# A change to a kernel

A Trainium2 kernel in raw Bass for eight cores. Each change is traced through the code before it is run; then its result is given, and at the end why.

## The inputs

From the reference program:

~~~python
D_MODEL = 1024
BATCH = 32
SEQ = 2048
DEPTH = 1
EPS = 1e-6
NEG = -1e30
D_FF = 2816
MLA_HEADS = 8
Q_LORA = 256
KV_LORA = 128
QK_NOPE = 64
QK_ROPE = 32
V_HEAD = 64
ROPE_THETA = 10000.0
Q_BLOCK = 128
SWA_HEADS = 8
SWA_KV_HEADS = 2
SWA_HEAD_DIM = 64
WINDOW = 128
REL_BUCKETS = 32
REL_MAX_DIST = 128
MLA_OUT = MLA_HEADS * V_HEAD
SWA_OUT = SWA_HEADS * SWA_HEAD_DIM
D_MIX = MLA_OUT + SWA_OUT
IN_WIDTHS = (Q_LORA, KV_LORA + QK_ROPE, SWA_HEADS * SWA_HEAD_DIM,
             SWA_KV_HEADS * SWA_HEAD_DIM, SWA_KV_HEADS * SWA_HEAD_DIM)
D_IN = sum(IN_WIDTHS)
IN_SPLITS = tuple(int(s) for s in np.cumsum(IN_WIDTHS)[:-1])
kernel_name = "hymba_mla_swa_macaron_t5"
def setup_inputs(seed: int = 0) -> dict:
    key = jax.random.key(seed)
    ks = iter(jax.random.split(key, 32))
    L = DEPTH
    def w(shape, fan_in):
        return jax.random.normal(next(ks), shape, jnp.float32) * fan_in ** -0.5
    def gain(shape):
        return 1.0 + 0.02 * jax.random.normal(next(ks), shape, jnp.float32)
    return {
        "x": jax.random.normal(next(ks), (BATCH, SEQ, D_MODEL), jnp.float32),
        "g_ffn1": gain((L, D_MODEL)),
        "w_ffn1_gate": w((L, D_MODEL, D_FF), D_MODEL),
        "w_ffn1_up": w((L, D_MODEL, D_FF), D_MODEL),
        "w_ffn1_down": w((L, D_FF, D_MODEL), D_FF),
        "g_mix": gain((L, D_MODEL)),
        "w_in": w((L, D_MODEL, D_IN), D_MODEL),
        "g_q_a": gain((L, Q_LORA)),
        "w_q_b": w((L, Q_LORA, MLA_HEADS * (QK_NOPE + QK_ROPE)), Q_LORA),
        "g_kv_a": gain((L, KV_LORA)),
        "w_kv_b": w((L, KV_LORA, MLA_HEADS * (QK_NOPE + V_HEAD)), KV_LORA),
        "attn_sinks": 0.5 * jax.random.normal(next(ks), (L, SWA_HEADS), jnp.float32),
        "rel_bias": 0.5 * jax.random.normal(next(ks), (REL_BUCKETS, SWA_HEADS), jnp.float32),
        "g_out_mla": gain((L, MLA_OUT)),
        "g_out_swa": gain((L, SWA_OUT)),
        "w_o": w((L, D_MIX, D_MODEL), D_MIX),
        "g_ffn2": gain((L, D_MODEL)),
        "w_ffn2_gate": w((L, D_MODEL, D_FF), D_MODEL),
        "w_ffn2_up": w((L, D_MODEL, D_FF), D_MODEL),
        "w_ffn2_down": w((L, D_FF, D_MODEL), D_FF),
        "g_final": gain((D_MODEL,)),
    }
~~~

## The kernel

This version passes the check below. Parts that the changes do not touch are left out, as marked.

~~~python
import contextlib
import math
import numpy as np
import concourse.bass as bass
import concourse.mybir as mybir
from concourse.bass_utils import run_bass_kernel_spmd
F32 = mybir.dt.float32
BF16 = mybir.dt.bfloat16
I32 = mybir.dt.int32
AF = mybir.ActivationFunctionType
ALU = mybir.AluOpType
D = 1024
S = 2048
DFF = 2816
NFC = DFF // 128
T = 512
NTI = S // T
EPS = 1e-6
NEG = -30000.0
SC_MLA = 96.0 ** -0.5
SC_SWA = 0.125
HCH = 12
HALVES = ((0, 12, 0, 0), (12, 10, 1, 0))
QUARTERS = ((0, 6, 0, 0), (6, 6, 0, 6), (12, 5, 1, 0), (17, 5, 1, 5))
NA = 4
NB = 3
NM = 3
NMP = 21
M_COLS = {3: 640, 5: 640, 11: 512}
NHS = 3
FG = 2
MARG = {0: 45.0, 1: 30.0}
MAGIC = 1597463007.0
D_POOL = 1.25
MM = 0.2185
LAT = {"pe": 0.33, "act": 0.22, "dve": 0.18, "pool": 0.3}
SLACK_M = 0.6
SLACK_E = 0.2
LEAD_E = 10.0
DMA_BW = 300e3
DMA_FIX = 2.2
# ... lines 42 to 45 left out
    def __init__(self):
        self.ops = []
        self.last_w = {}
        self.readers = {}
        self.vt = 0.0
        self.m = None
        self.slack = 0.0
# ... lines 53 to 79 left out
    def op(self, eng, reads, writes, fn, dur, vt=None):
        o = Op()
        o.eng, o.reads, o.writes, o.fn, o.dur = eng, tuple(reads), tuple(writes), fn, dur
        o.vt = self.vt if vt is None else vt
        o.m = self.m
        o.kind = "op"
        o.nbytes = 0
        o.slack = self.slack if eng == "pe" else 0.0
        return self._add(o, o.reads, o.writes)
    def dma(self, eng, sem, reads, writes, out, in_, nbytes, vt=None, slack=0.0):
        o = Op()
        sem = sem + "_" + eng
        o.eng, o.reads, o.writes = eng, tuple(reads), tuple(writes)
        o.args = (sem, out, in_)
        o.dur = 0.42 if eng in ("sp", "act") else 0.9
        o.vt = self.vt if vt is None else vt
        o.m = self.m
        o.kind = "dma"
        o.nbytes = nbytes
        o.slack = slack
        return self._add(o, o.reads, o.writes + (("dsem", sem),))
# ... lines 101 to 165 left out
class Tracker:
    def __init__(self, nc, es):
        self.nc = nc
        self.engs = {"pe": nc.tensor, "act": nc.scalar, "dve": nc.vector, "pool": nc.gpsimd, "sp": nc.sync}
        self.sems = {}
        self.cnt = {}
        for e in ("pe", "act", "dve", "pool"):
            self.sems[e] = es.enter_context(nc.semaphore("sem_" + e))
# ... lines 174 to 179 left out
    def dma_sem(self, name):
        if name not in self.dma_sems:
            self.dma_sems[name] = [self.es.enter_context(self.nc.semaphore("dsem_" + name)), 0]
        return self.dma_sems[name]
    def _wait(self, e, tok):
        name, sem, val = tok
        if name == "pe" and e == "pe":
            return
        if self.seen[e].get(name, 0) >= val:
            return
        self.engs[e].wait_ge(sem, val)
        self.seen[e][name] = val
    def _deps(self, e, reads, writes):
        toks = {}
        def add(tok):
            if tok is None:
                return
            if toks.get(tok[0], (None, None, -1))[2] < tok[2]:
                toks[tok[0]] = tok
        for k in reads:
            add(self.last_w.get(k))
        for k in writes:
            add(self.last_w.get(k))
            for t in self.readers.get(k, {}).values():
                add(t)
        for tok in toks.values():
            self._wait(e, tok)
    def _commit(self, tok, reads, writes):
        for k in reads:
            self.readers.setdefault(k, {})[tok[0]] = tok
        for k in writes:
            self.last_w[k] = tok
            self.readers[k] = {}
    def op(self, e, reads, writes, fn):
        self._deps(e, reads, writes)
        inst = fn()
        self.cnt[e] += 1
        inst.then_inc(self.sems[e], 1)
        self._commit((e, self.sems[e], self.cnt[e]), reads, writes)
    def dma(self, q, semname, reads, writes, out, in_):
        self._deps(q, reads, writes)
        s = self.dma_sem(semname)
        if s[1] > 0:
            self._wait(q, ("d_" + semname, s[0], s[1]))
        inst = self.engs[q].dma_start(out=out, in_=in_)
        s[1] += 16
        inst.then_inc(s[0], 16)
        self._commit(("d_" + semname, s[0], s[1]), reads, writes)
def build_program(NSEQ):
    nc = bass.Bass("TRN2", target_bir_lowering=False)
    NT = NSEQ * NTI
    def din(name, shape, dt=F32):
        return nc.dram_tensor(name, list(shape), dt, kind="ExternalInput").ap()
    def dscr(name, shape, dt=BF16):
        return nc.dram_tensor(name, list(shape), dt, kind="Internal").ap()
    xT = din("xT", [NSEQ, D, S])
    outT = nc.dram_tensor("outT", [NSEQ, D, S], F32, kind="ExternalOutput").ap()
# ... lines 237 to 248 left out
    with contextlib.ExitStack() as es:
        es.enter_context(nc.allow_low_precision("bf16 matmul operands, fp32 accumulation"))
        tr = Tracker(nc, es)
        G = Graph()
        base = (nc.sbuf_base + 63) // 64 * 64
        addr = [base]
        def sb(name, shape, dt, at=None):
            per = 4 if dt in (F32, I32) else 2
            for d in shape[1:]:
                per *= d
            off = addr[0] if at is None else at
            t = nc.alloc_sbuf_tensor_at("sb_" + name, list(shape), dt, offset=off)
            if at is None:
                addr[0] = (addr[0] + per + 31) // 32 * 32
            return t
        def here():
            return addr[0]
        h = [sb(f"h{i}", [128, 8, T], F32) for i in range(NHS)]
        aKT = here()
        KT = sb("KT", [128, NTI, 8, T], BF16)
        aVA = here()
        VA = sb("VA", [128, 16, 8, 65], BF16)
        ksz = sb("ksz", [128, 5, 2, 128], BF16)
        VS = sb("VS", [128, 5, 2, 65], BF16)
        aX = here()
        PT = sb("PT", [128, 8, T], BF16)
        um = sb("um", [128, 8, T], BF16, at=aX)
        aY = here()
        QT = sb("QT", [128, 8, T], BF16)
        uo = sb("uo", [128, 8, T], BF16, at=aY)
        QS = sb("QS", [128, 4, T], BF16)
# ... lines 280 to 293 left out
        trM = sb("trM", [128, 256], BF16, at=aW + 2048)
        u1 = sb("u", [128, 8, T], BF16)
        act1 = sb("act", [128, HCH, T], BF16)
        tb = sb("tb", [128, 2, T], F32)
        slotA = [sb(f"slotA{i}", [128, 2048], BF16) for i in range(NA)]
        slotB = [sb(f"slotB{i}", [128, 1536], BF16) for i in range(NB)]
        aF = here()
        acF = sb("acF", [128, T], F32)
        trF = sb("trF", [128, 128], BF16, at=aF)
        slotM = [sb(f"slotM{i}", [128, 1024], BF16) for i in range(NM)]
        Bb = sb("Bb", [128, 2, 8, 128], F32)
        sqF = sb("sqF", [128, 2, T], BF16)
        sqM = sb("sqM", [128, 2, T], BF16)
        sel = sb("sel", [128, 4, 128], BF16)
        gains = sb("gains", [128, 43], F32)
# ... lines 309 to 324 left out
        PS = [es.enter_context(nc.psum_tensor(f"ps{i}", [128, 512], F32)) for i in range(8)]
        def P(b):
            return ("P", b)
        def hk(n, kc):
            return ("h", n % NHS, kc)
        def ktk(ti, hd):
            return [("KT", ti, hd, 0), ("KT", ti, hd, 1)]
        VAALL = [("VA", kb) for kb in range(16)]
        def d_act(n, ap=0):
            return 0.19 + n * 0.000833 + 0.093 * ap
        def d_dve(n, mode=1):
            return 0.16 + n / 960.0 / mode
        first_deps = {}
        def load_x(n, pieces, q, vt, after=()):
            si, ti = divmod(n, NTI)
            w = 8 // pieces
            for i in range(pieces):
                G.dma(q, f"x{n % NHS}_{i}_{pieces}", after, [hk(n, kc) for kc in range(i * w, (i + 1) * w)],
                      h[n % NHS][:, i * w:(i + 1) * w, :],
                      xT[si, i * w * 128:(i + 1) * w * 128, ti * T:(ti + 1) * T].rearrange("(k p) t -> p k t", p=128),
                      w * 128 * T * 4, vt=vt + i * 0.01, slack=15.0 if n >= 2 else 0.0)
        load_x(0, 8, "sp", -5000)
        G.dma("act", "gn", [], [("gains",)], gains[:], gains_in, 22000, vt=-5000)
        G.dma("pool", "c0", [], [("ident",)], ident[:], cst_in[:, 0:128], 65536, vt=-5000)
        G.dma("pool", "c1", [], [("cmin",)], cmin[:], cst_in[:, 128:256], 65536, vt=-4000)
        for i, v in enumerate((1.0 / 1024, 1.0 / 256, 1.0 / 128)):
            G.op("dve", [], [("onesc", i)], lambda i=i, v=v: nc.vector.memset(onesc[:, i:i + 1], v), 0.1, vt=-5000)
# ... lines 352 to 361 left out
        def newton(a, b, w, tag):
            kk = (tag,)
            x, y, t1_, t2_ = b[:, 0, 0:w], b[:, 3, 0:w], b[:, 1, 0:w], b[:, 2, 0:w]
            G.op("dve", [kk], [kk], lambda: nc.vector.tensor_scalar(
                out=t1_.bitcast(I32), in0=x.bitcast(I32), scalar1=1, scalar2=None,
                op0=ALU.logical_shift_right), 0.12)
            G.op("dve", [kk], [kk], lambda: nc.vector.tensor_scalar(
                out=y.bitcast(I32), in0=t1_.bitcast(I32), scalar1=-1.0, scalar2=MAGIC, op0=ALU.mult,
                op1=ALU.add), 0.12)
            for _ in range(3):
                G.op("dve", [kk], [kk], lambda: nc.vector.tensor_tensor(out=t1_, in0=y, in1=y, op=ALU.mult), 0.12)
                G.op("dve", [kk], [kk], lambda: nc.vector.scalar_tensor_tensor(
                    out=t2_, in0=t1_, scalar=-0.5, in1=x, op0=ALU.mult, op1=ALU.mult), 0.12)
                G.op("dve", [kk], [kk], lambda: nc.vector.scalar_tensor_tensor(
                    out=y, in0=t2_, scalar=1.5, in1=y, op0=ALU.add, op1=ALU.mult), 0.12)
        def eps_in(src, skeys, b, w, tag, scale=1.0):
            G.op("dve", skeys, [(tag,)], lambda: nc.vector.tensor_scalar(
                out=b[:, 0, 0:w], in0=src, scalar1=scale, scalar2=EPS, op0=ALU.mult, op1=ALU.add), 0.12)
        def bcast(nw, nwb, tag, ng, bank, trow, tkeys):
            src = nw[:, 3, 0:4 * ng].rearrange("p (g j) -> p g j", j=4)
            G.op("dve", [(tag,)], [(tag + "b",)], lambda: nc.vector.tensor_copy(
                out=nwb[:, 0:ng, 0:4], in_=src), 0.12)
            G.op("dve", [(tag,), (tag + "b",)], [(tag + "b",)], lambda: nc.vector.tensor_tensor(
                out=nwb[:, 0:ng, 4:8], in0=src, in1=nwb[:, 0:ng, 0:4], op=ALU.subtract), 0.12)
            tp = PS[bank][:].bitcast(BF16)
            def tr4():
                inst = None
                for g in range(ng):
                    inst = nc.tensor.transpose(tp[:, g * 128:(g + 1) * 128], nwb[:, g, :], ident[:])
                return inst
            G.op("pe", [(tag + "b",), ("ident",)], [P(bank)], tr4, ng * 0.06)
            G.op("dve", [P(bank)], tkeys, lambda: nc.vector.tensor_copy(
                out=trow[:, 0:ng * 128], in_=tp[:, 0:ng * 128]), 0.2)
        def spread(trow, tkeys, g, bank):
            def mm():
                inst = None
                for j in range(4):
                    inst = nc.tensor.matmul(PS[bank][:, j * 128:(j + 1) * 128], lhsT=sel[:, j, :],
                                            rhs=trow[:, g * 128:(g + 1) * 128], start=(j == 0), stop=True,
                                            skip_group_check=True)
                return inst
            G.op("pe", tkeys + [("sel",)], [P(bank)], mm, 4 * 0.06)
        assert addr[0] <= nc.sbuf_usable_end, (addr[0], nc.sbuf_usable_end)
        G.op("dve", [], [("sel",)], lambda: nc.vector.memset(sel[:], 0.0), 0.3, vt=-4000)
        G.op("dve", [], [("nwFb",)], lambda: nc.vector.memset(nwFb[:], 0.0), 0.1, vt=-4000)
        G.op("dve", [], [("nwMb",)], lambda: nc.vector.memset(nwMb[:], 0.0), 0.2, vt=60)
        G.op("dve", [("ident",), ("sel",)], [("sel",)], lambda: nc.vector.tensor_tensor(
            out=sel[0:32], in0=ident[0:32, 0:4].unsqueeze(2).to_broadcast([32, 4, 128]),
            in1=ident[0:32, 4:8].unsqueeze(2).to_broadcast([32, 4, 128]), op=ALU.add), 0.7, vt=-3000)
        def stat_mm(sq, s, skey, bank, col, first, last, oc=0):
            def mm():
                inst = None
                for j in range(4):
                    inst = nc.tensor.matmul(PS[bank][:, col + j:col + j + 1], lhsT=sq[:, s, j * 128:(j + 1) * 128],
                                            rhs=onesc[:, oc:oc + 1], start=(first and j == 0), stop=last,
                                            skip_group_check=True)
                return inst
            G.op("pe", [skey, ("onesc", oc)], [P(bank)], mm, 0.14)
        def h_stats(n, sq, skey, acc, akey, bank, direct=False):
            hc = h[n % NHS]
            for c in range(8):
                s = c % 2
                G.op("act", [hk(n, c)], [(skey, s)], lambda c=c, s=s: nc.scalar.activation(
                    out=sq[:, s, :], in_=hc[:, c, :], func=AF.Square), d_act(512))
                if direct:
                    stat_mm(sq, s, (skey, s), bank, 0, c == 0, c == 7)
                elif c == 1:
                    G.op("pool", [(skey, 0), (skey, 1)], akey, lambda: nc.gpsimd.tensor_tensor(
                        out=acc, in0=sq[:, 0, :], in1=sq[:, 1, :], op=ALU.add), D_POOL)
                elif 1 < c < 6:
                    G.op("pool", [(skey, s)] + akey, akey, lambda s=s: nc.gpsimd.tensor_tensor(
                        out=acc, in0=sq[:, s, :], in1=acc, op=ALU.add), D_POOL)
                elif c == 6:
                    G.op("pool", [(skey, 0)] + akey, [(skey, 0)], lambda: nc.gpsimd.tensor_tensor(
                        out=sq[:, 0, :], in0=sq[:, 0, :], in1=acc, op=ALU.add), D_POOL)
                    stat_mm(sq, 0, (skey, 0), bank, 0, True, False)
                elif c == 7:
                    stat_mm(sq, 1, (skey, 1), bank, 0, False, True)
        fpos = [0.0]
        phase_at = {}
        a_cnt = [0]
        b_cnt = [0]
        f_bank = [0]
        f_wide = [3]
        def fbank():
            b = f_bank[0] % f_wide[0]
            f_bank[0] += 1
            return b
        cast_first = [True, True]
        done = set()
        later = []
        lead = [1000.0]
        pn = [0]
        ring_a = [(slotA[i][:], [("A", i)]) for i in range(NA)]
        ring_ak = ring_a + [(slotK[i][:], [k for x in range(4) for k in ktk(i // 2, 4 * (i % 2) + x)])
                            for i in range(4)]
        a_ring = [ring_ak]
        def gu_item(f, c):
            ring = a_ring[0]
            s = a_cnt[0] % len(ring)
            a_cnt[0] += 1
            view, keys = ring[s]
            if cast_first[f] and ("A", c) not in done:
                G.dma("pool", f"A{s}", first_deps.pop(c, []) if f == 0 else [], keys, view, wgu_in[f][c], 1150000,
                      vt=fpos[0] - 30)
                later.append(lambda: G.dma("sp", f"As{s}", keys + [("pace", f, pn[0], c)], [("scrA", f, c)], wgu_s[f][c], view,
                                           524288, vt=fpos[0] - 10))
            else:
                G.dma("sp", f"A{s}", [("scrA", f, c)], keys, view, wgu_s[f][c], 524288, vt=fpos[0] - 25)
            return view, keys
        def d_item(f, grp, dc):
            c_lo, nch, hf, off = grp
            i = hf * 8 + dc
            n = nch * 128
            o = off * 128
            if nch <= 6:
                s = b_cnt[0] % (2 * NB)
                b_cnt[0] += 1
                view = slotB[s // 2][:, (s % 2) * 768:(s % 2) * 768 + n]
                keys = [("B", s // 2, s % 2)]
                parts = [1 if off else 0]
            else:
                b_cnt[0] = (b_cnt[0] + 1) // 2 * 2
                s = b_cnt[0] % (2 * NB)
                b_cnt[0] += 2
                view = slotB[s // 2][:, 0:n]
                keys = [("B", s // 2, 0), ("B", s // 2, 1)]
                parts = [0, 1]
            sk = [("scrB", f, i, p) for p in parts]
            if cast_first[f] and ("B", i) not in done:
                G.dma("pool", f"B{s}", [("pace", f, pn[0], 2 if f == 0 else 0)], keys, view, wd_in[f][i][:, o:o + n], 1123 * n // 2, vt=fpos[0] - 24)
                G.dma("sp", f"Bs{s}", keys, sk, wd_s[f][i][:, o:o + n], view, 256 * n, vt=fpos[0] - 5)
            else:
                G.dma("sp", f"B{s}", sk, keys, view, wd_s[f][i][:, o:o + n], 256 * n, vt=fpos[0] - 20)
            return view, keys
        def pe_f(reads, writes, fn, nmm, vt=None):
            G.op("pe", reads, writes, fn, nmm * MM, vt=fpos[0] if vt is None else vt)
            fpos[0] += nmm * MM
        def pre_u(n, gcol, ub, ukey, vt, direct=False):
            G.vt = vt
            hc = h[n % NHS]
            h_stats(n, sqF, "sqF", acF[:], [("acF",)], 7, direct)
            eps_in(PS[7][:, 0:4], [P(7)], nwF, 4, "nwF")
            newton(None, nwF, 4, "nwF")
            bcast(nwF, nwFb, "nwF", 1, 7, trF, [("acF",)])
            spread(trF, [("acF",)], 0, 7)
            for kc in range(8):
                G.op("dve", [hk(n, kc), P(7), ("gains",)], ukey(kc), lambda kc=kc: nc.vector.scalar_tensor_tensor(
                    out=ub[:, kc, :], in0=hc[:, kc, :], scalar=gains[:, gcol + kc:gcol + kc + 1],
                    in1=PS[7][:], op0=ALU.mult, op1=ALU.mult), d_dve(512))
        def ukey1(kc):
            return [("u", kc)]
        def ukey2(kc):
            return ktk(3, kc)
        def ffn(f, tiles, groups, lag=1, hooks={}):
            items = []
            for g in groups:
                items += [("gu", g, lc) for lc in range(g[1])] + [("d", g, dc) for dc in range(8)]
            slots = {}
            tcount = [0]
            def step(k, n, ub, uk, a0):
                kind, grp, i = items[k]
                f_wide[0] = 7 if len(tiles) > 1 and grp is not groups[-1] else 3
                c_lo, nch = grp[0], grp[1]
                view, keys = slots[k]
                hc = h[n % NHS]
                if kind == "gu":
                    w = view.rearrange("p (a k f) -> p a k f", a=2, k=8)
                    UK = [x for kc in range(8) for x in uk(kc)]
                    gb, ubk = fbank(), fbank()
                    def mm(a, bank, lo, hi):
                        inst = None
                        for kc in range(lo, hi):
                            inst = nc.tensor.matmul(PS[bank][:], lhsT=w[:, a, kc, :], rhs=ub[:, kc, :],
                                                    start=(kc == 0), stop=(kc == 7))
                        return inst
                    if k == 0:
                        for kc in range(8):
                            pe_f(uk(kc) + keys, [P(gb)], lambda kc=kc: nc.tensor.matmul(
                                PS[gb][:], lhsT=w[:, 0, kc, :], rhs=ub[:, kc, :], start=(kc == 0),
                                stop=(kc == 7)), 1)
                    else:
# ... lines 544 to 546 left out
                    tcount[0] += 1
                    dv = fpos[0] - lead[0]
                    ak = [("act", a0 + i)]
                    G.op("act", [P(gb)], [("tb", t)], lambda: nc.scalar.activation(
# ... lines 551 to 553 left out
                    G.op("dve", [("tb", t), P(gb)], [("tb", t)], lambda: nc.vector.scalar_tensor_tensor(
                        out=tb[:, t, :], in0=tb[:, t, :], scalar=1.0, in1=PS[gb][:], op0=ALU.add,
                        op1=ALU.mult), d_dve(512), vt=dv)
                    G.op("dve", [("tb", t), P(ubk)], ak, lambda: nc.vector.tensor_tensor(
# ... lines 558 to 560 left out
                w = view.rearrange("p (f d) -> p f d", d=128)
                bank = fbank()
                def mmd(lo, hi):
                    inst = None
                    for c in range(lo, hi):
                        inst = nc.tensor.matmul(PS[bank][:], lhsT=w[:, c, :], rhs=act1[:, a0 + c, :],
                                                start=(c == 0), stop=(c == nch - 1))
                    return inst
                cuts = (0, nch - 3, nch - 2, nch - 1, nch) if dc == 0 else (0, nch // 2, nch)
                for lo, hi in zip(cuts[:-1], cuts[1:]):
                    pe_f([("act", a0 + c) for c in range(lo, hi)] + keys, [P(bank)],
                         lambda lo=lo, hi=hi: mmd(lo, hi), hi - lo)
                G.op("dve", [P(bank), hk(n, dc)], [hk(n, dc)], lambda: nc.vector.scalar_tensor_tensor(
                    out=hc[:, dc, :], in0=PS[bank][:], scalar=0.25, in1=hc[:, dc, :], op0=ALU.mult,
                    op1=ALU.add), d_dve(512), vt=fpos[0] - lead[0])
            for n, *_ in tiles:
                phase_at.setdefault((f, n, "s"), fpos[0])
            for k in range(len(items) + (lag if len(tiles) > 1 else 0)):
                if k in hooks:
                    hooks[k]()
                if k < len(items):
                    kind, grp, i = items[k]
                    pn[0] = tiles[0][0]
                    slots[k] = gu_item(f, grp[0] + i) if kind == "gu" else d_item(f, grp, i)
                    step(k, *tiles[0])
                    for fn in later:
                        fn()
                    later.clear()
                    phase_at[(f, tiles[0][0], "e")] = fpos[0]
                if len(tiles) > 1 and k >= lag:
                    step(k - lag, *tiles[1])
                    phase_at[(f, tiles[1][0], "e")] = fpos[0]
        def final_out(n, vt, last, wide=4):
            si, ti = divmod(n, NTI)
            G.vt = vt
            hc = h[n % NHS]
            h_stats(n, sqF, "sqF", acF[:], [("acF",)], 7, last)
            eps_in(PS[7][:, 0:4], [P(7)], nwF, 4, "nwF")
            newton(None, nwF, 4, "nwF")
            bcast(nwF, nwFb, "nwF", 1, 7, trF, [("acF",)])
            spread(trF, [("acF",)], 0, 7)
            for kc in range(8):
                G.op("dve", [hk(n, kc), P(7), ("gains",)], [hk(n, kc)],
                     lambda kc=kc: nc.vector.scalar_tensor_tensor(
                         out=hc[:, kc, :], in0=hc[:, kc, :], scalar=gains[:, 24 + kc:25 + kc], in1=PS[7][:],
                         op0=ALU.mult, op1=ALU.mult), d_dve(512))
                w = 1 if last else wide
                if (kc + 1) % w == 0:
                    k0 = kc + 1 - w
                    i = k0 // w
                    G.dma("sp" if last else "pool", f"o{n % NHS}_{i}_{w}", [hk(n, k) for k in range(k0, kc + 1)], [],
                          outT[si, k0 * 128:(kc + 1) * 128, ti * T:(ti + 1) * T].rearrange("(k p) t -> p k t", p=128),
                          hc[:, k0:kc + 1, :], w * 262144)
        m_cnt = [0]
        mb_rr = [0]
        pt_rr = [0]
        m_cast = [True]
        ring_m = [(slotM[i][:], [("M", i)]) for i in range(NM)]
        ring_mk = ring_m + [(KT[:, 1 + i // 4, 2 * (i % 4):2 * (i % 4) + 2, :].rearrange("p a t -> p (a t)"),
                             ktk(1 + i // 4, 2 * (i % 4)) + ktk(1 + i // 4, 2 * (i % 4) + 1)) for i in (0, 1, 2, 3, 6, 7)]
        ring_m1 = ring_m + [(KT[:, 2 + i // 4, 2 * (i % 4):2 * (i % 4) + 2, :].rearrange("p a t -> p (a t)"),
                             ktk(2 + i // 4, 2 * (i % 4)) + ktk(2 + i // 4, 2 * (i % 4) + 1)) for i in range(8)]
        m_tile = [0]
        def m_item(i):
            ring = ring_mk if m_cast[0] else ring_m1 if m_tile[0] == 1 else ring_m
            s = m_cnt[0] % len(ring)
            m_cnt[0] += 1
            view, keys = ring[s]
            n = M_COLS.get(i, 1024)
            view = view[:, 0:n]
            if m_cast[0] and i < 13:
                G.dma("pool", f"Mc{s}", [("pace", 0, 0, 13 + i // 2)], keys, view, wm_in[i][:, 0:n], 562 * n)
                G.dma("sp", f"Ms{s}", keys, [("scrM", i)], wm_s[i][:, 0:n], view, 256 * n)
            else:
# ... lines 635 to 640 left out
                ko = ktk(2, 2 * x) + ktk(2, 2 * x + 1)
                wob = KT[:, 2, 2 * x:2 * x + 2, :].rearrange("p a t -> p (a t)")
                G.dma("sp", f"wof{x}", [], kk, wof[:, x, :], wm_in[13 + dc], 524288, vt=v + 4 * dc - 6)
                G.op("dve", kk + [("gains",)], ko,
                     lambda x=x, wob=wob: nc.vector.tensor_tensor(
                         out=wob.rearrange("p (k f) -> p k f", k=8),
                         in0=wof[:, x, :].rearrange("p (k f) -> p k f", k=8),
                         in1=gains[:, 35:43].unsqueeze(2).to_broadcast([128, 8, 128]), op=ALU.mult), 1.3,
                     vt=v + 4 * dc)
                G.dma("sp", f"wob{x}", ko, [("scrM", 13 + dc)], wm_s[13 + dc], wob, 262144, vt=v + 4 * dc)
        MB = (3, 4, 5, 6)
        SB3 = (3, 4, 5)
        def mbank(pool=MB):
            b = pool[mb_rr[0] % len(pool)]
            mb_rr[0] += 1
            return b
            n = M_COLS.get(i, 1024)
            view = view[:, 0:n]
        UMK = [("X", kc) for kc in range(8)]
        def mixer(n):
            si, ti = divmod(n, NTI)
            hc = h[n % NHS]
            G.m = n
            m_tile[0] = n
            G.slack = SLACK_M if 2 < n < NT - 2 else SLACK_E
            t1, t2 = wt[:, 0, :], wt[:, 1, :]
            W0, W1 = ("W", 0), ("W", 1)
            R = [("R", j) for j in range(4)]
            G.dma("sp", "rope", [("pace", 0, 0, 16)] if n == 0 else [], [R[0], R[1]], rope[:].rearrange("p a t -> p (a t)"), rope_in[ti], 524288)
            bst = mbank()
            h_stats(n, sqM, "sqM", t2, [W1], bst, n < 2 or n >= NT - 2)
            eps_in(PS[bst][:, 0:4], [P(bst)], nwM, 4, "nwM")
            newton(None, nwM, 4, "nwM")
            bcast(nwM, nwMb, "nwM", 1, bst, trM, [W1])
            spread(trM, [W1], 0, bst)
            for kc in range(8):
                G.op("dve", [hk(n, kc), P(bst), ("gains",)], [("X", kc)], lambda kc=kc: nc.vector.scalar_tensor_tensor(
                    out=um[:, kc, :], in0=hc[:, kc, :], scalar=gains[:, 8 + kc:9 + kc], in1=PS[bst][:],
                    op0=ALU.mult, op1=ALU.mult), d_dve(512))
            def proj(i, fine=False):
                view, mk = m_item(i)
                b = mbank()
                w = view.rearrange("p (k f) -> p k f", k=8)
                cuts = (0, 1, 2, 3, 4, 5, 6, 7, 8) if fine else (0, 4, 8)
                for lo, hi in zip(cuts[:-1], cuts[1:]):
                    def mm(lo=lo, hi=hi):
                        inst = None
                        for kc in range(lo, hi):
                            inst = nc.tensor.matmul(PS[b][:], lhsT=w[:, kc, :], rhs=um[:, kc, :],
                                                    start=(kc == 0), stop=(kc == 7))
                        return inst
                    G.op("pe", UMK[lo:hi] + mk, [P(b)], mm, MM * (hi - lo))
                return b
            G.dma("sp", "ropek", [("pace", 0, 0, 16)] if n == 0 else [], [R[2]],
                  ropek[:].rearrange("p a j x i -> p (a j x i)"), ropek_in[ti], 131072)
            G.op("dve", [], [R[3]], lambda: nc.vector.memset(kt_tok[:], 0.0), 0.3)
            bq = [proj(0, True), proj(1)]
            bkv = proj(2)
            bst2 = mbank()
            for i, (b, col, oc, first) in enumerate(((bq[0], 0, 1, True), (bq[1], 0, 1, False), (bkv, 4, 2, False))):
                s = i % 2
                G.op("act", [P(b)], [("sqM", s)], lambda b=b, s=s: nc.scalar.activation(
                    out=sqM[:, s, :], in_=PS[b][:], func=AF.Square), d_act(512))
                stat_mm(sqM, s, ("sqM", s), bst2, col, first, i >= 1, oc)
            eps_in(PS[bst2][:, 0:8], [P(bst2)], nwM, 8, "nwM")
            newton(None, nwM, 8, "nwM")
            bcast(nwM, nwMb, "nwM", 2, bst2, trM, [W1])
            spread(trM, [W1], 0, bst2)
            G.op("act", [P(bst2)], [W0], lambda: nc.scalar.copy(out=t1, in_=PS[bst2][:]), d_act(512))
            spread(trM, [W1], 1, bst2)
            G.op("act", [P(bst2)], [W1], lambda: nc.scalar.copy(out=t2, in_=PS[bst2][:]), d_act(512))
            for c in range(2):
                G.op("dve", [P(bq[c]), W0, ("gains",)], [("Z", c)], lambda c=c: nc.vector.scalar_tensor_tensor(
                    out=cqn[:, c, :], in0=PS[bq[c]][:], scalar=gains[:, 32 + c:33 + c], in1=t1,
                    op0=ALU.mult, op1=ALU.mult), d_dve(512))
            G.op("dve", [P(bkv), W1, ("gains",)], [("Z", 2)], lambda: nc.vector.scalar_tensor_tensor(
                out=ckvn[:], in0=PS[bkv][:], scalar=gains[:, 34:35], in1=t2, op0=ALU.mult, op1=ALU.mult), d_dve(512))
            blk = [(4 * ti + j) % 5 for j in range(4)]
            bk = proj(4)
            segs = []
            j = 0
            while j < 4:
                e = j
                while e + 1 < 4 and blk[e + 1] == blk[e] + 1:
                    e += 1
                segs.append((j, e + 1))
# ... lines 727 to 735 left out
            for half, i in enumerate((3, 5)):
                view, mk = m_item(i)
                wv = view.rearrange("p (k f) -> p k f", f=160)
                for j in range(4):
                    def vmm(j=j, half=half, wv=wv):
                        inst = None
                        for k in range(4):
                            kc = 4 * half + k
                            inst = nc.tensor.matmul(PS[bv[j // 2]][:, (j % 2) * 160:(j % 2) * 160 + 160],
                                                    lhsT=um[:, kc, j * 128:(j + 1) * 128], rhs=wv[:, k, :],
                                                    start=(kc == 0 and j % 2 == 0), stop=(kc == 7),
                                                    skip_group_check=True)
                        return inst
                    G.op("pe", UMK[4 * half:4 * half + 4] + mk, [P(bv[j // 2])], vmm, 4 * 0.07)
            for x in range(2):
# ... lines 751 to 765 left out
                for par in range(2):
# ... lines 767 to 769 left out
                    G.op("dve", [("kx", 0), ("kx", 1)], [R[3]], lambda ov=ov, o=o: nc.vector.tensor_tensor(
                        out=ov, in0=kx[:, 0, o:o + 2], in1=kx[:, 1, o:o + 2], op=ALU.add), 0.2)
            bt = mbank()
            ktp = PS[bt][:].bitcast(BF16)
            def ktr():
                inst = None
                for j in range(4):
                    inst = nc.tensor.transpose(ktp[:, j * 128:(j + 1) * 128], kt_tok[:, j, :], ident[:])
                return inst
# ... lines 779 to 793 left out
            def qmm(sl, i):
                b = mbank()
                w = sl[0].rearrange("p (b k f) -> p b k f", k=2, f=128)
                def mm():
                    inst = None
                    for kc in range(2):
                        inst = nc.tensor.matmul(PS[b][:], lhsT=w[:, i, kc, :], rhs=cqn[:, kc, :],
                                                start=(kc == 0), stop=(kc == 1))
                    return inst
                G.op("pe", [("Z", 0), ("Z", 1)] + sl[1], [P(b)], mm, 2 * MM)
                return b
            ba, bb = qmm(qs1, 0), qmm(qs1, 1)
            for x, (p1, p2, op) in enumerate(((ba, bb, ALU.subtract), (bb, ba, ALU.add))):
                G.op("dve", [P(p1), R[0], R[1]], [W0], lambda p1=p1: nc.vector.tensor_tensor(
                    out=t1, in0=PS[p1][:], in1=rope[:, 0, :], op=ALU.mult), d_dve(512))
                G.op("dve", [P(p2), R[0], R[1]], [W1], lambda p2=p2: nc.vector.tensor_tensor(
                    out=t2, in0=PS[p2][:], in1=rope[:, 1, :], op=ALU.mult), d_dve(512))
                G.op("dve", [W0, W1], [("Z", 3)], lambda op=op: nc.vector.tensor_tensor(
                    out=qr[:], in0=t1, in1=t2, op=op), d_dve(512))
                for pr in range(4):
                    G.op("dve", [("Z", 3)], [("Y", 2 * pr, 1 + x), ("Y", 2 * pr + 1, 1 + x)],
# ... lines 815 to 825 left out
            for pr in range(4):
                b = mbank()
                G.op("pe", [("Z", 2)] + mkv, [P(b)], lambda b=b, pr=pr: nc.tensor.matmul(
                    PS[b][:], lhsT=wkv[:, pr * 128:(pr + 1) * 128], rhs=ckvn[:], start=True, stop=True), MM)
                for x in range(2):
                    eng = "act" if x == 0 else "dve"
                    def cp(b=b, x=x, pr=pr, eng=eng):
                        o, i = KT[0:64, ti, 2 * pr + x, :], PS[b][64 * x:64 * x + 64, :]
                        if eng == "act":
                            return nc.scalar.copy(out=o, in_=i)
                        return nc.vector.tensor_copy(out=o, in_=i)
                    G.op(eng, [P(b)], [("KT", ti, 2 * pr + x, 0)], cp, d_act(512) if x == 0 else d_dve(512))
            for j in range(4):
                b = mbank()
                kb = 4 * ti + j
                G.op("pe", [("Z", 2)] + mkv, [P(b)], lambda b=b, j=j: nc.tensor.matmul(
                    PS[b][:], lhsT=ckvn[:, j * 128:(j + 1) * 128], rhs=wkv[:, 512:1024], start=True, stop=True), MM)
                G.op("act", [P(b)], [("VA", kb)], lambda b=b, kb=kb: nc.scalar.copy(
                    out=VA[:, kb, :, 0:64], in_=PS[b][:].rearrange("p (h d) -> p h d", h=8)), d_act(512))
            nkb = 4 * ti + 4
            steps = [(hd, kb) for hd in range(8) for kb in range(nkb)]
            LA = 5
            info = {}
            def emit_scores(i):
# ... lines 850 to 852 left out
                N = T - q0
                kti, kk = divmod(kb, 4)
                b = mbank(SB3)
                G.op("pe", ktk(kti, hd) + [("Y", hd, 0), ("Y", hd, 1), ("Y", hd, 2)], [P(b)], lambda: nc.tensor.matmul(
                    PS[b][:, 0:N], lhsT=KT[:, kti, hd, kk * 128:(kk + 1) * 128], rhs=QT[:, hd, q0:T],
                    start=True, stop=True), MM * N / 512)
                ps = pt_rr[0] % 8
                pt_rr[0] += 1
# ... lines 861 to 866 left out
            def emit_pv(i):
# ... lines 868 to 870 left out
                def mm():
                    inst = None
                    for j in range(j0, 4):
                        inst = nc.tensor.matmul(PS[ob][:, j * 65:(j + 1) * 65],
                                                lhsT=PT[:, ps, (j - j0) * 128:(j - j0 + 1) * 128],
                                                rhs=VA[:, kb, hd, :], start=(kb == 0 and j == 0),
                                                stop=(kb == 4 * ti + j), skip_group_check=True)
                    return inst
                G.op("pe", [("X", ps), ("VA", kb)], [P(ob)], mm, 0.034 * (4 - j0))
# ... lines 880 to 893 left out
            def whichs_of(j):
                return ([0] if 4 * ti + j > 0 else []) + [1]
            def swa_scores(j):
                for g in range(2):
                    for wh in whichs_of(j):
                        bl = (4 * ti + j - 1 + wh) % 5
                        b = mbank(SB3)
                        G.op("pe", [("ksz", bl, g, 0)] + [("QS", pr) for pr in range(4)], [P(b)],
                             lambda b=b, bl=bl, g=g: nc.tensor.matmul(
                                 PS[b][:], lhsT=ksz[:, bl, g, :], rhs=QS[:, :, j * 128:(j + 1) * 128],
                                 start=True, stop=True), MM)
                        G.op("dve", [P(b)] + [("Bb", 4 * g + x) for x in range(4)], [P(b)],
                             lambda b=b, g=g, wh=wh: nc.vector.scalar_tensor_tensor(
                                 out=PS[b][:], in0=PS[b][:], scalar=SC_SWA,
                                 in1=Bb[:, wh, 4 * g:4 * g + 4, :].rearrange("p h q -> p (h q)"),
                                 op0=ALU.mult, op1=ALU.add), d_dve(512))
                        ps = pt_rr[0] % 8
                        pt_rr[0] += 1
# ... lines 912 to 914 left out
            def swa_pv(j):
                sl = j % 2
                for g in range(2):
                    ob = 6
                    def pv(g=g):
                        inst = None
                        first = True
                        wl = whichs_of(j)
                        for hh in range(4):
                            for wi, wh in enumerate(wl):
                                ps, bl = pts[(j, g, wh)]
                                inst = nc.tensor.matmul(PS[ob][:, hh * 65:(hh + 1) * 65],
                                                        lhsT=PT[:, ps, hh * 128:(hh + 1) * 128],
                                                        rhs=VS[:, bl, g, :], start=first,
                                                        stop=(wi == len(wl) - 1), skip_group_check=True)
                                first = False
                        return inst
                    G.op("pe", [("X", pts[(j, g, wh)][0]) for wh in whichs_of(j)] +
                         [("VS", pts[(j, g, wh)][1]) for wh in whichs_of(j)], [P(ob)], pv, 0.28)
                    ov = PS[ob][:, 0:260].rearrange("p (h c) -> p h c", c=65)
                    G.op("dve", [P(ob), ("esink",)], [("den", g)], lambda g=g, ov=ov: nc.vector.tensor_tensor(
                        out=den[:, g, :], in0=ov[:, :, 64], in1=esink[:, 4 * g:4 * g + 4], op=ALU.add), 0.16)
                    G.op("dve", [("den", g)], [("den", g)], lambda g=g: nc.vector.reciprocal(
                        out=den[:, g, :], in_=den[:, g, :]), 0.18)
# ... lines 939 to 943 left out
            def swa_stats(j):
                sl = j % 2
                G.op("act", [R[j]], [("sqM", 0), ("ssq", j)], lambda: nc.scalar.activation(
                    out=sqM[:, 0, :], in_=om[:, j, :], func=AF.Square, accum_out=ssq[:, j, 0:1]), d_act(512) + 0.1)
                G.op("act", [("Z", 2 * sl), ("Z", 2 * sl + 1)], [("sqM", 1), ("ssq", j)],
                     lambda: nc.scalar.activation(out=sqM[:, 1, :], in_=osw[:, sl, :], func=AF.Square,
                                                  accum_out=ssq[:, j, 1:2]), d_act(512) + 0.1)
            def swa_finish(p):
# ... lines 952 to 967 left out
                    def trn(sl=sl, pt=pt):
                        inst = None
                        for c in range(8):
                            inst = nc.tensor.transpose(pt[:, c * 128:(c + 1) * 128],
                                                       onb[:, sl, c * 128:(c + 1) * 128], ident[:])
                        return inst
# ... lines 974 to 985 left out
            UOK = [("Y", c, x) for c in range(8) for x in range(3)]
            for dc in range(8):
# ... lines 988 to 991 left out
                    def mm(lo=lo, hi=hi, b=b, w=w):
                        inst = None
                        for kc in range(lo, hi):
                            inst = nc.tensor.matmul(PS[b][:], lhsT=w[:, kc, :], rhs=uo[:, kc, :],
                                                    start=(kc == 0), stop=(kc == 7))
                        return inst
                    G.op("pe", UOK + mk, [P(b)], mm, 4 * MM)
                G.op("dve", [P(b), hk(n, dc)], [hk(n, dc)], lambda b=b, dc=dc: nc.vector.tensor_tensor(
                    out=hc[:, dc, :], in0=PS[b][:], in1=hc[:, dc, :], op=ALU.add), d_dve(512))
            mb_rr[0] = 0
            G.m = None
            G.slack = 0.0
        one = lambda n, a0=0: (n, u1, ukey1, a0)
        two = lambda n, a0=0: (n, u2, ukey2, a0)
        outs = []
        def flush():
            for m in outs:
                final_out(m, fpos[0] + 1, False)
                if m + 3 < NT:
                    load_x(m + 3, 1, "pool", fpos[0] + 2)
            outs.clear()
        def precast(kind, i, n, c, v):
            if kind == "A":
                G.dma("pool", f"cv{i % 8}", [("pace", 0, n, c)], [("scrA", 1, i)], wgu_s[1][i], wgu_in[1][i], 786432, vt=v)
            else:
                G.dma("pool", f"cw{i % 8}", [("pace", 0, n, c)], [("scrB", 1, i, 0), ("scrB", 1, i, 1)], wd_s[1][i],
                      wd_in[1][i], 862000, vt=v)
            done.add((kind, i))
        late = [("A", i) for i in range(12, NFC)] + [("B", i) for i in range(8, 16)]
        PA, PB = late[:8], late[8:14]
        pre_u(0, 0, u1, ukey1, -2000, True)
        first_deps.update({0: [hk(0, 4)], 1: [hk(0, 5)], 2: [hk(0, 7)]})
        first_deps.update({i: [hk(1, min(7, 2 * i - 5))] for i in range(3, 8)})
        def second():
            load_x(1, 4, "sp", -4900, [hk(0, 7)])
            pre_u(1, 0, u2, ukey2, -1500, True)
        ffn(0, [one(0), two(1, 6)], QUARTERS, 3, {2: second})
        cast_first[0] = False
        a_ring[0] = ring_a
        for x, i in enumerate(PA):
            precast(i[0], i[1], 0, 8 + x * 13 // len(PA), 90 + x * 130 // len(PA))
        fold_wo(fpos[0] + 4)
        load_x(2, 2, "sp", 80, [("pace", 0, 0, 9)])
        G.dma("sp", "bt", [("pace", 0, 0, 12)], [("Bb", hd) for hd in range(8)], Bb[:].rearrange("p w h q -> p (w h q)"), bt_in,
              1048576, vt=90)
        G.dma("sp", "mi", [("pace", 0, 0, 12)], [("W", 0)], mi[:].rearrange("p w q -> p (w q)"), cst_in[:, 256:512], 131072, vt=89)
        G.op("dve", [("W", 0)] + [("Bb", hd) for hd in range(8)], [("Bb", hd) for hd in range(8)],
             lambda: nc.vector.tensor_tensor(out=Bb[:], in0=Bb[:],
                                             in1=mi[:].unsqueeze(2).to_broadcast([128, 2, 8, 128]), op=ALU.add),
             2.4, vt=120)
        seq = [(0, 2), (1, 0), (1, 1)]
        for n in range(3, NT):
            seq += [(0, n), (1, n - 1)]
        seq.append((1, NT - 1))
        if NT >= 16:
            k = seq.index((0, NT - 1))
            seq[k - 1], seq[k] = seq[k], seq[k - 1]
        for f, n in seq:
            if f == 1:
                mixer(n)
                m_cast[0] = False
            pre_u(n, 16 * f, u1, ukey1, fpos[0] - 24, n >= NT - 2 and f == 1 or n < 2 + (f == 0))
            flush()
            b0 = fpos[0]
            lead[0] = LEAD_E if (f, n) in ((0, 2), (1, 0), (1, NT - 3), (1, NT - 2)) else 1000.0
            ffn(f, [one(n)], HALVES)
            if (f, n) == (0, 2):
                for x, i in enumerate(PB):
                    precast(i[0], i[1], 2, 4 + x * 16 // len(PB), b0 + 25 + x * 90 // len(PB))
            if f == 1:
                cast_first[1] = False
                outs.append(n)
        final_out(NT - 1, fpos[0] - 25, True)
        win = {}
        if NT >= 16:
            a, b = phase_at[(0, NT - 2, "e")], phase_at[(1, NT - 1, "s")] - 14.0
            win[NT - 2] = (a, (a + b) / 2)
            win[NT - 1] = ((a + b) / 2, b)
        by_m = {}
        for o in G.ops:
            if o.m is not None:
                by_m.setdefault(o.m, []).append(o)
        prev = 0.0
        for n in sorted(by_m):
            if n not in win:
                win[n] = (max(prev, phase_at[(0, n, "e")]), phase_at[(1, n, "s")] - MARG.get(n, 28.0))
            w0, w1 = win[n]
            prev = w1
            tot = 0.0
            pos = []
            for o in by_m[n]:
                pos.append(tot)
# ... lines 1084 to 1092 left out
        for nm, s in tr.dma_sems.items():
            if nm[0] == "o":
                nc.gpsimd.wait_ge(s[0], s[1])
                nc.sync.wait_ge(s[0], s[1])
        nc_span[0] = G
    return nc
nc_span = [None]
def _t5_bucket(dist):
    n = np.maximum(dist, 0)
    max_exact = 16
    nf = np.maximum(n, 1).astype(np.float32)
    large = max_exact + (np.log(nf / max_exact) / math.log(128 / max_exact) * (32 - max_exact)).astype(np.int32)
    large = np.minimum(large, 31)
    return np.where(n < max_exact, n, large)
# ... lines 1107 to 1136 left out
def _kc(w):
    K, F = w.shape
    return np.ascontiguousarray(w.reshape(K // 128, 128, F).transpose(1, 0, 2))
# ... lines 1140 to 1180 left out
    def gl(g):
        return np.asarray(g, f32).reshape(-1, 128).T
# ... lines 1183 to 1189 left out
_PROG_CACHE = {}
def kernel(**inputs):
    x = np.asarray(inputs["x"], np.float32)
    B = x.shape[0]
# ... lines 1194 to 1210 left out
~~~

## The check

Each version is built for the chip and then run in the instruction-level simulator with its race detector on. The run must end, and the outputs must be finite and agree with the reference within bounds. A version can fail by a data race, a semaphore race, a deadlock, NaN or inf, wrong values, a read of memory that it has not written, or a refusal by the build. The simulator fills memory that was never written with NaN and refuses most reads of bytes that still belong to an earlier tile. The race detector takes semaphore waits and drains, with what follows from them, as order. Queue order serves between TensorE's matmuls and transposes, except in the row-tile case below; on another engine it does not order a compute instruction's write after an earlier compute instruction's read, whatever the distance. It also counts as data races, when nothing orders them, two engines on one PSUM bank and 32-partition quadrant, reads included; two matmuls from different row tiles of one tiling mode into one bank and quadrant; and two Pool instructions in which different Q7 cores both read or both write the same 16 partitions, the cores being counted from each operand's start partition. A wait on an engine's compute instruction covers its earlier compute instructions. Most reads of SBUF or PSUM bytes last written under another tensor's name are refused, padding included.

## Change 1, to the kernel above

~~~diff
--- before.py
+++ after.py
@@ -417,7 +417,7 @@
                                             skip_group_check=True)
                 return inst
             G.op("pe", [skey, ("onesc", oc)], [P(bank)], mm, 0.14)
-        def h_stats(n, sq, skey, acc, akey, bank, direct=False):
+        def h_stats(n, sq, skey, acc, akey, bank, direct=False, full=False):
             hc = h[n % NHS]
             for c in range(8):
                 s = c % 2
@@ -428,13 +428,17 @@
                 elif c == 1:
                     G.op("pool", [(skey, 0), (skey, 1)], akey, lambda: nc.gpsimd.tensor_tensor(
                         out=acc, in0=sq[:, 0, :], in1=sq[:, 1, :], op=ALU.add), D_POOL)
-                elif 1 < c < 6:
+                elif 1 < c < 6 or full and c == 6:
                     G.op("pool", [(skey, s)] + akey, akey, lambda s=s: nc.gpsimd.tensor_tensor(
                         out=acc, in0=sq[:, s, :], in1=acc, op=ALU.add), D_POOL)
                 elif c == 6:
                     G.op("pool", [(skey, 0)] + akey, [(skey, 0)], lambda: nc.gpsimd.tensor_tensor(
                         out=sq[:, 0, :], in0=sq[:, 0, :], in1=acc, op=ALU.add), D_POOL)
                     stat_mm(sq, 0, (skey, 0), bank, 0, True, False)
+                elif full and c == 7:
+                    G.op("pool", [(skey, 1)] + akey, [(skey, 1)], lambda: nc.gpsimd.tensor_tensor(
+                        out=sq[:, 1, :], in0=sq[:, 1, :], in1=acc, op=ALU.add), D_POOL)
+                    stat_mm(sq, 1, (skey, 1), bank, 0, True, True)
                 elif c == 7:
                     stat_mm(sq, 1, (skey, 1), bank, 0, False, True)
         fpos = [0.0]
@@ -497,10 +501,10 @@
         def pe_f(reads, writes, fn, nmm, vt=None):
             G.op("pe", reads, writes, fn, nmm * MM, vt=fpos[0] if vt is None else vt)
             fpos[0] += nmm * MM
-        def pre_u(n, gcol, ub, ukey, vt, direct=False):
+        def pre_u(n, gcol, ub, ukey, vt, direct=False, full=False):
             G.vt = vt
             hc = h[n % NHS]
-            h_stats(n, sqF, "sqF", acF[:], [("acF",)], 7, direct)
+            h_stats(n, sqF, "sqF", acF[:], [("acF",)], 7, direct, full)
             eps_in(PS[7][:, 0:4], [P(7)], nwF, 4, "nwF")
             newton(None, nwF, 4, "nwF")
             bcast(nwF, nwFb, "nwF", 1, 7, trF, [("acF",)])
@@ -594,7 +598,7 @@
             si, ti = divmod(n, NTI)
             G.vt = vt
             hc = h[n % NHS]
-            h_stats(n, sqF, "sqF", acF[:], [("acF",)], 7, last)
+            h_stats(n, sqF, "sqF", acF[:], [("acF",)], 7, last, True)
             eps_in(PS[7][:, 0:4], [P(7)], nwF, 4, "nwF")
             newton(None, nwF, 4, "nwF")
             bcast(nwF, nwFb, "nwF", 1, 7, trF, [("acF",)])
@@ -668,7 +672,7 @@
             R = [("R", j) for j in range(4)]
             G.dma("sp", "rope", [("pace", 0, 0, 16)] if n == 0 else [], [R[0], R[1]], rope[:].rearrange("p a t -> p (a t)"), rope_in[ti], 524288)
             bst = mbank()
-            h_stats(n, sqM, "sqM", t2, [W1], bst, n < 2 or n >= NT - 2)
+            h_stats(n, sqM, "sqM", t2, [W1], bst, n < 2 or n >= NT - 2, 2 < n)
             eps_in(PS[bst][:, 0:4], [P(bst)], nwM, 4, "nwM")
             newton(None, nwM, 4, "nwM")
             bcast(nwM, nwMb, "nwM", 1, bst, trM, [W1])
@@ -1050,7 +1054,8 @@
             if f == 1:
                 mixer(n)
                 m_cast[0] = False
-            pre_u(n, 16 * f, u1, ukey1, fpos[0] - 24, n >= NT - 2 and f == 1 or n < 2 + (f == 0))
+            pre_u(n, 16 * f, u1, ukey1, fpos[0] - 24, n >= NT - 2 and f == 1 or n < 2 + (f == 0),
+                  n > 2)
             flush()
             b0 = fpos[0]
             lead[0] = LEAD_E if (f, n) in ((0, 2), (1, 0), (1, NT - 3), (1, NT - 2)) else 1000.0
~~~

### Trace

1. The hunks, in order.
- Hunk 1 gives `h_stats` a parameter `full=False`.
- Hunk 2 changes the chunk chain. With `full`, c == 6 goes to the accumulate branch, which writes `acc`. A new c == 7 branch adds `acc` into `sq[:, 1, :]` on Pool and calls `stat_mm(sq, 1, (skey, 1), bank, 0, True, True)`. It touches `sqF` or `sqM`, `acF` or `t2`, and columns 0 to 3 of bank 7 or `bst`.
- Hunks 3 and 4 give `pre_u` the parameter and pass it on.
- Hunk 5 makes `final_out` pass `True`.
- Hunk 6 makes `mixer` pass `2 < n`.
- Hunk 7 makes the main loop's `pre_u` pass `n > 2`.
No shape, tile or DMA semaphore changes.

2. Branch selection, non-direct with `full`.
- c = 0 matches no branch, so only the Square into slot 0 is made.
- c = 1 writes `acc = sq0 + sq1`.
- c = 2, 3, 4, 5 add slots 0, 1, 0, 1.
- c = 6: `elif 1 < c < 6 or full and c == 6` binds as `(1<c<6) or (full and c==6)`, so it adds slot 0 (s = 0) into `acc`. The next `elif c == 6` is not reached.
- c = 7: `elif full and c == 7` stands before the plain `elif c == 7`, so it is taken. Slot 1 becomes square 7 + `acc`.
Squares 0 to 6 are in `acc` and square 7 is in slot 1, so all eight are summed, each once. Is anything counted twice through the remaining slot 0? No: the only `stat_mm` reads slot 1.

3. Without `full`, c = 6 goes to the old branch, with `acc` covering chunks 0 to 5. Slot 0 gets chunk 6 plus `acc`, then slot 1 is added by the second `stat_mm` with `first=False`. This path is unchanged; it serves the mixer and the f = 1 `pre_u` at n = 2.

4. Does a `direct` call reach the new branches? `if direct:` comes first in the chain. `final_out(NT - 1, ..., True)` therefore runs eight `stat_mm` calls with `c == 0` and `c == 7` as flags, regardless of `full`. The same holds for the mixer at n >= NT - 2, and for `pre_u` at n >= NT - 2 with f = 1. These are untouched.

5. PSUM flags in the new call. `start=(first and j == 0)` gives start at j = 0 and none at j = 1, 2, 3; `stop=last` is True for all four. The Trainium skill's PSUM page says that a starting matmul clears the written bits of the whole 2 KiB bank over the quadrants written, and that a later matmul without it overwrites where the bit is clear. Each output is M = 128 partitions by one column, so all four quadrants are cleared at j = 0. Columns 1, 2 and 3 then overwrite. Nothing needs to accumulate, since one call carries the entire sum. Was an accumulating second call lost that some column still needs? No, `eps_in` reads `PS[7][:, 0:4]` or `PS[bst][:, 0:4]`, and all four columns are written.

6. Scale. `onesc[:, 0:1]` holds 1/1024 and contracts 128 partitions. The sum over partitions of eight squares times 1/1024 is the mean over D = 1024, as before. `oc` defaults to 0 in the new call.

7. Precision. `sqF` and `sqM` are BF16, so the total over eight chunks is rounded to bf16 once per partition, where before the total over seven was rounded along with the eighth. A rounding of at most about 2^-9 relative, averaged over 128 partitions of positive terms, then enters a square root. It stays far below the bf16 error of the normalised activations. `acF` is F32. `t2` is `wt[:, 1, :]`; its declaration is left out, but the operand is the one the existing accumulate branch uses. This does not lead to wrong values.

8. The Pool chain and its waits.
- The c = 6 op reads `(skey, 0)` and `akey`, and writes `akey`.
- The c = 7 op reads `(skey, 1)` and `akey`, and writes `(skey, 1)`.
The GPSIMD page says that consecutive Pool instructions need a semaphore wait where one core reads what another wrote. Here, apart from a count it has already waited for, `_wait` skips only when `name == "pe" and e == "pe"`, so Pool waits on its own counter for the last write of `akey`. All operands also start at partition 0 and span 128 partitions, so each core remains on its own share.

9. Slot 0 after c = 6. The new op only reads it. `_commit` puts the Pool token in `readers[(skey, 0)]`. In the next `h_stats` the ACT Square at c = 0 writes `(skey, 0)`, and `_deps` adds every reader, so ACT waits for that Pool op. In the mixer the next user is the Square of `PS[bq[0]]` into `sqM[:, 0, :]`, written as `("sqM", s)` with s = 0. The same key closes it.

10. Slot 1. The c = 7 Square by ACT writes `(skey, 1)` after waiting for the Pool read at c = 5. The Pool add depends on that Square as last writer. The add updates its own input in place, with `in0` and `out` the same bf16 access pattern, element for element. `stat_mm` reads `[skey, ("onesc", oc)]`, and its last writer is now the Pool op, so TensorE waits on Pool's semaphore, not on ACT's. The next ACT write of slot 1 waits for the PE reader. The order is complete.

11. The reuse of `acc` bytes. `trF` lies at `aF`, the address of `acF`, and is written by DVE in `bcast` under `[("acF",)]`. Is the new late reader of `acc` (the c = 7 add) covered? It names `akey` among its reads, so `readers[("acF",)]` holds its Pool token, and DVE waits on it. For the mixer, `trM` at `aW + 2048` is written under `[W1]`, the key passed as `akey`. The same argument holds. The data chain add, `stat_mm`, `eps_in`, Newton, transpose, copy orders it as well.

12. Bank ownership. Before, PE first wrote `P(bank)` at c = 6; now it does so at c = 7. The write still names `[P(bank)]`, so it waits for the previous DVE readers of bank 7 (the eight `scalar_tensor_tensor` ops). FFN takes banks 0 to 6 at most through `f_wide`, and `mbank` takes 3 to 6. A later first write brings no second engine into the bank without a key.

13. Deadlock. `schedule` and `_add` are left out, so the emission order cannot be traced. As printed, each op names its keys and depends only on ops inserted earlier, and each Tracker wait is for a token already committed. A wait therefore always points to an earlier emitted instruction. One more Pool op shifts counts, but `self.cnt[e]` supplies the values.

14. Legality. The new Pool op has SBUF operands only (bf16, F32 in, bf16 out), the same operand types as the existing c = 6 form. No PSUM operand appears. The lambdas bind `sq` and `acc` from one `h_stats` call, and the c = 6 branch binds `s=s`. Arguments are positional: `direct, full` in `pre_u`, `last, True` in `final_out`, and the seventh and eighth in the mixer, all matching the signature.

15. Weighing. No fault was found. The riskiest new access is Pool's in-place write of `sq[:, 1, :]` between the ACT Square and the TensorE read. It is closed by the key `(skey, 1)` in the op's reads and writes and in `stat_mm`'s reads. The added bf16 rounding is small. The forecast is a pass, with the left-out scheduler as the main residue of doubt.

Verdict before the run: it passes the check (chance of passing: 95 in 100).

### Result

The version passed the check.

## Why change 1 passed

A near version read memory that it had not written, or went out of bounds:

~~~text
RuntimeError: Attempt to read data for sbuf tensor sb_acF_77 (id: 40) accessed memory that's potentially conflicting with
  - sb_trF_78 (line 260, 
~~~

From that version to this one:

~~~diff
--- before.py
+++ after.py
@@ -436,5 +436,5 @@
                         out=sq[:, 0, :], in0=sq[:, 0, :], in1=acc, op=ALU.add), D_POOL)
                     stat_mm(sq, 0, (skey, 0), bank, 0, True, False)
-                elif full:
+                elif full and c == 7:
                     G.op("pool", [(skey, 1)] + akey, [(skey, 1)], lambda: nc.gpsimd.tensor_tensor(
                         out=sq[:, 1, :], in0=sq[:, 1, :], in1=acc, op=ALU.add), D_POOL)
~~~

The change is safest or weakest at c == 0. There `h_stats` must only square chunk 0 into slot 0, because `acc` has no value yet. For `acF` its first 256 bytes per partition still hold `trF`, which `bcast` wrote for the previous statistics through `at=aF`.

The line that keeps this right is `elif full and c == 7:`. With it c == 0 matches no branch. The Pool add at c == 1 then writes all 512 columns of `acc` before c == 2 reads them. At c == 7 `acc` holds squares 0 to 6 and slot 1 holds square 7, so one `stat_mm` with start and stop carries the whole sum.

The near version had `elif full:`. With `full` and not `direct`, c == 0 fell through to it and read `in1=acc`. The message names a read of `sb_acF` that meets bytes of `sb_trF`, which is this read. It does not say whether `pre_u` or `final_out` made it.

The deciding rule comes from the stated check and the message: most reads of SBUF or PSUM bytes last written under another tensor's name are refused, this one among them. The code supplies the overlap. By the code, the stray sum would not reach the result: the Square at c == 1 rewrites slot 1, and the `stat_mm` at c == 7 starts afresh; not run on a chip.

The trace in hindsight. The forecast was right. Step 2 decided it: "c = 0 matches no branch" is the point on which the near version failed, and step 5 closed the single-call PSUM flags. Step 15 instead called the in-place write of `sq[:, 1, :]` the riskiest access. Step 11 followed the `trF` overlap only forwards, to the next writer, and did not ask about the first read of `acc`.

Step 1 is false in "Hunks 3 and 4 give `pre_u` the parameter", "Hunk 5 makes `final_out`", "Hunk 6 makes `mixer`" and "Hunk 7 makes the main loop's": the diff has six hunks, and these are 3, 4, 5 and 6. Step 13 rested on the left-out `schedule` and `_add`; the pass settles that doubt for the simulator, and the rounding doubt of step 7.

To carry over. When a loop's if/elif chain gains a branch guarded by a flag, list every index that matched no branch before, and check that none now reads an accumulator whose bytes another tensor's name last wrote.
